# A change to a kernel

A Trainium2 kernel in raw Bass. Each change is traced through the code before it is run; then its result is given, and at the end why.

## The inputs

From the reference program:

~~~python
D_MODEL = 1024
BATCH = 1
SEQ = 1024
DEPTH = 2
GRID_W = 64
CTX_LEN = 256
RET_HEADS = 8
RET_DK = 64
RET_DV = 64
QK_WIDTH = RET_HEADS * RET_DK
RET_WIDTH = RET_HEADS * RET_DV
CONV_CH = 512
CONV_WIDTH = 31
MIX_WIDTH = RET_WIDTH + CONV_CH
D_FF = 4 * D_MODEL
CHUNK = 128
ROPE_BASE = 10000.0
LN_EPS = 1e-5
DEEPNORM_ALPHA = (2 * DEPTH) ** 0.25
DEEPNORM_BETA = (8 * DEPTH) ** -0.25
Q_OFF = 0
K_OFF = Q_OFF + QK_WIDTH
V_OFF = K_OFF + QK_WIDTH
G_OFF = V_OFF + RET_WIDTH
A_OFF = G_OFF + RET_WIDTH
B_OFF = A_OFF + CONV_CH
IN_WIDTH = B_OFF + CONV_CH
kernel_name = 'hybrid_retention_conformer_dit'
_drawn_inputs = setup_inputs
def setup_inputs(seed: int = 0) -> dict:
    key = jax.random.key(seed)
    ks = jax.random.split(key, 22)
    f32 = jnp.float32
    def nrm(k, shape, s):
        return jax.random.normal(k, shape, f32) * s
    base_rate = jnp.log(-jnp.log1p(-(2.0 ** (-5.0 - jnp.arange(RET_HEADS, dtype=f32)))))
    v_scale = jnp.ones((IN_WIDTH,), f32).at[V_OFF:G_OFF].set(DEEPNORM_BETA)
    return {
        'x': nrm(ks[0], (BATCH, SEQ, D_MODEL), 1.0),
        'c': nrm(ks[1], (BATCH, D_MODEL), 1.0),
        'ctx': nrm(ks[2], (BATCH, CTX_LEN, D_MODEL), 1.0),
        'c_ctx': nrm(ks[3], (D_MODEL,), 1.0),
        'w_ada': nrm(ks[4], (DEPTH, D_MODEL, 6 * D_MODEL), 0.5 * D_MODEL ** -0.5),
        'b_ada': nrm(ks[5], (DEPTH, 6 * D_MODEL), 0.01),
        'w_in': nrm(ks[6], (DEPTH, D_MODEL, IN_WIDTH), D_MODEL ** -0.5) * v_scale,
        'ret_log_rate_fwd': base_rate + nrm(ks[7], (DEPTH, RET_HEADS), 0.1),
        'ret_log_rate_bwd': base_rate + nrm(ks[8], (DEPTH, RET_HEADS), 0.1),
        'ret_gn_w': 1.0 + nrm(ks[9], (DEPTH, RET_WIDTH), 0.02),
        'ret_gn_b': nrm(ks[10], (DEPTH, RET_WIDTH), 0.02),
        'conv_w': nrm(ks[11], (DEPTH, CONV_WIDTH, CONV_CH), CONV_WIDTH ** -0.5),
        'conv_b': nrm(ks[12], (DEPTH, CONV_CH), 0.02),
        'conv_ln_w': 1.0 + nrm(ks[13], (DEPTH, CONV_CH), 0.02),
        'conv_ln_b': nrm(ks[14], (DEPTH, CONV_CH), 0.02),
        'w_out': nrm(ks[15], (DEPTH, MIX_WIDTH, D_MODEL), DEEPNORM_BETA * MIX_WIDTH ** -0.5),
        'ln1_w': 1.0 + nrm(ks[16], (DEPTH, D_MODEL), 0.02),
        'ln1_b': nrm(ks[17], (DEPTH, D_MODEL), 0.02),
        'w_ff1': nrm(ks[18], (DEPTH, D_MODEL, D_FF), D_MODEL ** -0.5),
        'w_ff2': nrm(ks[19], (DEPTH, D_FF, D_MODEL), DEEPNORM_BETA * D_FF ** -0.5),
        'ln2_w': 1.0 + nrm(ks[20], (DEPTH, D_MODEL), 0.02),
        'ln2_b': nrm(ks[21], (DEPTH, D_MODEL), 0.02),
    }
def setup_inputs(seed=0):
    import zlib
    import numpy as np
    out = dict(_drawn_inputs(seed))
    spreads = {}
    factors = {'b_ada': 6.312,
     'ret_log_rate_fwd': 22.648,
     'ret_log_rate_bwd': 22.712,
     'ret_gn_w': 41.925,
     'ret_gn_b': 41.938,
     'conv_b': 8.0,
     'conv_ln_w': 34.129,
     'conv_ln_b': 34.402}
    for name, (base, spread) in spreads.items():
        noise = np.random.default_rng([zlib.crc32(name.encode()), seed]).standard_normal(out[name].shape)
        drawn = base * np.exp(spread * noise) if base else spread * noise
        out[name] = jnp.asarray(drawn.astype(out[name].dtype))
    for name, factor in factors.items():
        out[name] = (out[name] * factor).astype(out[name].dtype)
    return out
~~~

## The kernel

This version passes the check below. Parts that the changes do not touch are left out, as marked.

~~~python
from contextlib import ExitStack
import numpy as np
import concourse.bass as bass
from concourse import mybir
from concourse.alu_op_type import AluOpType as ALU
F32 = mybir.dt.float32
F32R = mybir.dt.float32r
ACT = mybir.ActivationFunctionType
AX = mybir.AxisListType
P = 128
D = 1024
KT = D // P
DEPTH = 2
CTX_TILES, LAT_TILES = 2, 8
NT = CTX_TILES + LAT_TILES
NTOK = NT * P
HEADS, DK = 8, 64
PAIRS = HEADS // 2
CONV = 512
TAPS = 31
REACH = TAPS // 2
# ... lines 22 to 27 left out
UNIT = 1024
BLK = 256
NBLK = FF // BLK
RING = 6
IN_UNITS, OUT_UNITS = 24, 8
LAYER_UNITS = IN_UNITS + OUT_UNITS + 4 * NBLK
UT = REACH + CTX_TILES * P + 2 * REACH + LAT_TILES * P + REACH
def tiles_of(layer):
    return list(range(0 if layer < DEPTH - 1 else CTX_TILES, NT))
# ... lines 37 to 58 stand in the diff
    rows = []
# ... lines 60 to 70 stand in the diff
                plan += [("ada_bias_load", g) for g, half in ada[:2 * ADA_BUFS] if half]
        now = ready[:1] if ready and ready[0] in scored else []
        if n < len(steps):
            for p, t in now:
                plan.append(("values", p, t))
# ... lines 76 to 79 left out
        else:
# ... lines 81 to 89 left out
            if ada and not evacs:
                plan.append(("ada", *ada[0]))
                g, half = ada.pop(0)
                if half:
                    rows.append(g)
            for p, t in now:
                plan.append(("values", p, t))
                valued.add(ready.pop(0))
        while evacs and evacs[0] <= n:
# ... lines 99 to 104 stand in the diff
        while posts and k < 2 and evac_at.get(posts[0], n) < n:
            kind, p, t = steps[posts[0]]
# ... lines 107 to 124 stand in the diff
    i = np.arange(P, dtype=f)
    dist = i[None, :] - i[:, None]
    cols = np.stack([-(i + 1), -(P - i), -(P - 1 - i), -i], axis=1)
    inv = np.power(f(10000.0), -(np.arange(DK // 4, dtype=f) / f(DK // 4))).astype(f)
# ... lines 129 to 134 left out
    rope = rope.reshape(NT, P, 2, DK // 2).transpose(1, 0, 2, 3)
    const = np.concatenate([np.eye(P, dtype=f), -np.maximum(dist, 0), -np.maximum(-dist, 0), cols], axis=1)
    return {"const_cols": np.ascontiguousarray(const, dtype=f),
            "const_rope": np.ascontiguousarray(rope, dtype=f)}
# ... lines 139 to 145 stand in the diff
        1: "kdec_done mask_arg mask_exp zero_set",
        2: "dec_op one_added",
# ... lines 148 to 151 left out
    }
    counts = {name: k for k, names in each.items() for name in names.split()}
# ... lines 154 to 161 stand in the diff
        counts[name] = q_tiles
    for name in "qd_done sd_done score_done prob_done val_done comb_a comb_b comb_done".split():
        counts[name] = ret_steps
# ... lines 165 to 171 left out
def build(nc, x, c, ctx, c_ctx, w_ada, b_ada, w_in, rate_f, rate_b, gn_w, gn_b, conv_w, conv_b,
          cln_w, cln_b, w_out, ln1_w, ln1_b, w_ff1, w_ff2, ln2_w, ln2_b, const_cols, const_rope, out):
    es = ExitStack()
    with es:
# ... lines 176 to 183 left out
        cv_d = nc.dram_tensor("conv_columns", (DEPTH, 4, P, NTOK), F32, kind="Internal").ap()
        x_d = nc.dram_tensor("residual_rows", (LAT_TILES * P, D), F32, kind="Internal").ap()
# ... lines 186 to 188 left out
        x_hi, x_lo = x_hl[:, 0], x_hl[:, 1]
# ... lines 190 to 211 left out
        ident = keep(P)
# ... lines 213 to 219 left out
        cw = keep(4, TAPS)
        cb = keep(4)
# ... lines 222 to 231 left out
        X = work[:, XA:YA].rearrange("p (t d) -> p t d", d=D)
        m = carver(XA, WORK)
        v_sb = m(NT, P)
        qk_t = m(NT, 2, P)
        kv_u = m(NT, 2, DK)
        state = m(NT, 2, DK)
        u_t = m(2, UT)
        acc = m(NTOK)
# ... lines 240 to 242 left out
        qk_rot = m(2, 2 * P)
        rot_tmp = m(2 * P)
        v_dec = m(2 * P)
# ... lines 246 to 248 left out
        q_diag = diag_both[:, 0:4 * P].rearrange("p (a b) -> p a b", a=2)
# ... lines 250 to 257 stand in the diff
        y = carver(YA, WORK)
# ... lines 259 to 271 left out
        ada_w = [plain[:, i % 2, :, (i // 2) * 512:(i // 2) * 512 + 512] for i in range(ADA_BUFS)]
# ... lines 273 to 280 stand in the diff
        cond_in, cond_ready = sem("cond_in"), sem("cond_ready")
# ... lines 282 to 287 left out
        S = {name: sem(name) for name in counts}
        S.update({name: [sem(f"{name}{i}") for i in range(2)] for name in pairs})
        def counted_before(l):
            base = {name: 0 for name in S}
            for before in range(l):
                for part in layer_counts(before):
                    for name, count in part.items():
                        base[name] += count
# ... lines 296 to 312 stand in the diff
            if u < OUT_UNITS:
                k = 2 * (u % 4)
                src = w_out[l, k * P:(k + 2) * P, (u // 4) * 512:(u // 4 + 1) * 512]
                return [(slice(0, UNIT), src.rearrange("(k p) n -> p k n", p=P))]
            u -= OUT_UNITS
            return mlp_unit_parts(l, u // 4, u % 4)
        def mlp_unit_parts(l, b, s):
            if s < 2:
                src = w_ff1[l, :, bass.ds(b * BLK + s * P, P)].rearrange("(k p) n -> p k n", p=P)
            else:
                src = w_ff2[l, bass.ds(b * BLK + (s - 2) * P, P), :]
            return [(slice(0, UNIT), src)]
        def fetch(act, parity, parts):
            for cols, src in parts:
# ... lines 327 to 329 left out
                act.dma_start(dst, src).then_inc(raw_in[parity], 32 // len(parts))
        def slot(s, part):
            if s < 4:
                return (w_hi, w_lo)[part][:, s, :]
            return (h_hi, h_lo)[part][:, :, :].rearrange("p a b -> p (a b)")[:, (s - 4) * UNIT:(s - 3) * UNIT]
        def mlp_slot(place):
            return (place + 2) % 4
# ... lines 337 to 349 stand in the diff
                if l:
                    eng.wait_ge(S["y_done"], BEFORE[l - 1]["y_done"] + 2 * len(tiles_of(l - 1)) * NBLK)
            elif u < n_in:
                unit_released(eng, l, u - RING)
            else:
                unit_released(eng, l, {0: n_in - 6, 1: n_in - 5, 2: n_in - 2, 3: n_in - 1}[u - n_in])
        def split_high(act, l, u, following):
# ... lines 357 to 359 left out
            nc.scalar.activation(slot(slot_of(u), 0), raw[:, un % 2, :], ACT.Copy).then_inc(w_high, 1)
# ... lines 361 to 377 left out
        def project(pe, l, u0, t, out_ps, first_tile, last_tile, done):
            cols = slice(t * P, (t + 1) * P)
            for k in range(KT):
                u = u0 + k // 2
                if first_tile and k % 2 == 0:
                    pe.wait_ge(w_ready, l * LAYER_UNITS + u + 1)
                wc = slice((k % 2) * 512, (k % 2) * 512 + 512)
                s = slot_of(u)
                mm = three_passes(out_ps, x_hi[:, k, cols], x_lo[:, k, cols], slot(s, 0)[:, wc], slot(s, 1)[:, wc],
                                  k == 0, k == KT - 1)
                if last_tile and k in (1, 3, 5):
                    mm.then_inc(w_used, 1)
            mm.then_inc(done, 1)
# ... lines 391 to 441 left out
        def conv_ranges(l):
            lat = 2 * REACH + CTX_TILES * P
            runs = [(CTX_TILES * P, 512, lat), (CTX_TILES * P + 512, 512, lat + 512)]
            return ([(0, CTX_TILES * P, 0)] if l < DEPTH - 1 else []) + runs
        def row_of(l, p, t):
            T = tiles_of(l)
# ... lines 448 to 450 left out
        def _(sp):
# ... lines 452 to 486 left out
            for l in range(DEPTH):
# ... lines 488 to 501 left out
                steps, plan = PLANS[l]
                q = 0
                R = len(conv_ranges(l))
                for a in plan:
                    if a[0] == "evac" and steps[a[1]][0] == "Q":
                        _, p, t = steps[a[1]]
                        sp.wait_ge(S["evac_q"], s0["evac_q"] + q + 1)
                        sp.dma_start(g_d[l, t * P:(t + 1) * P, p * P:(p + 1) * P], g_out[:, q % 2, :]).then_inc(S["g_st"][q % 2], 16)
                        q += 1
                    if a[0] == "values":
                        _, p, t = a
                        r = row_of(l, p, t)
# ... lines 514 to 525 stand in the diff
                ada_stored(ada_all - ADA_LATE)
                for par in range(2):
                    sp.wait_ge(S["g_st"][par], s0["g_st"] + 16 * (NT * PAIRS // 2))
                    sp.wait_ge(S["o_st"][par], s0["o_st"] + 16 * (n * PAIRS // 2))
                sp.wait_ge(S["cv_st"], s0["cv_st"] + 64)
                def residual(j):
# ... lines 532 to 535 left out
                    if l:
                        src = x_d[(t - CTX_TILES) * P:(t - CTX_TILES + 1) * P, :]
                    elif t < CTX_TILES:
                        src = ctx[0, t * P:(t + 1) * P, :]
                    else:
                        src = x[0, (t - CTX_TILES) * P:(t - CTX_TILES + 1) * P, :]
# ... lines 542 to 582 left out
        def _(pe):
# ... lines 584 to 587 left out
            def transpose_step(l, which, j):
                s0, base = BEFORE[l], N_IN0 * which
                t0, n, k = in_chunks(l, which)[j]
# ... lines 591 to 595 left out
                for i in range(n):
                    mm = nc.tensor.transpose(tr_bank(which, j)[:, i * P:(i + 1) * P], X[:, t0 + i, k * P:(k + 1) * P], ident)
                mm.then_inc(S["tr_in"], 1)
            pe.wait_ge(ada_row, ADA_FIRST)
            for l in range(DEPTH):
# ... lines 601 to 618 stand in the diff
                pe.wait_ge(S["split_in"], s0["split_in"] + N_IN0)
                pe.wait_ge(S["zero_set"], s0["zero_set"] + 1)
# ... lines 621 to 652 stand in the diff
                        pe.wait_ge(S["qd_done"], s0["qd_done"] + r + 1)
                        if r:
                            pe.wait_ge(S["prob_done"], s0["prob_done"] + r)
                        nc.tensor.matmul(ps_sc[:, 0:2 * P], qk_t[:, t, 1, :], q_diag[:, r % 2, :], start=True, stop=True).then_inc(S["score_done"], 1)
                    elif a[0] == "values":
                        _, p, t = a
                        r = row_of(l, p, t)
                        pe.wait_ge(S["prob_done"], s0["prob_done"] + r + 1)
                        pe.wait_ge(S["sd_done"], s0["sd_done"] + r + 1)
                        if r:
                            pe.wait_ge(S["comb_b"], s0["comb_b"] + r)
                        for h in range(2):
                            nc.tensor.matmul(ps_o[:, h * DK:(h + 1) * DK], probs[:, r % 2, h * P:(h + 1) * P], v_sb[:, t, h * DK:(h + 1) * DK], start=True, stop=True)
                        nc.tensor.matmul(ps_o[:, P:3 * P], qk_t[:, t, 0, :], s_diag[:, r % 2, :], start=True, stop=True).then_inc(S["val_done"], 1)
                    elif a[0] == "ada":
                        _, g, half = a
# ... lines 669 to 674 stand in the diff
                        pe.wait_ge(S["cv_in"][st % 2], s0["cv_in"] + 16 * (st // 2 + 1))
# ... lines 676 to 690 stand in the diff
                    if j >= 0:
# ... lines 692 to 696 left out
                    if 0 <= j < n:
# ... lines 698 to 703 left out
                        for k in range(KT):
                            mm = nc.tensor.transpose(ps_m[k // 4][:, (k % 4) * P:(k % 4 + 1) * P], X[:, T[j], k * P:(k + 1) * P], ident)
# ... lines 706 to 712 left out
                chunks = chunks_of(l)
                HB, YB, NY = 2 * len(chunks), 2 * n, share_banks(l)
                u0 = l * LAYER_UNITS + IN_UNITS + OUT_UNITS
                def hidden(b, ci, first):
                    t0, nt = chunks[ci]
# ... lines 718 to 761 left out
        def _(act):
# ... lines 763 to 769 left out
            def load(l, u):
                split_high(act, l, u, next_unit(l, u))
            def modulate_step(l, which, j):
                s0, base = BEFORE[l], N_IN0 * which
                t0, n, k = in_chunks(l, which)[j]
# ... lines 775 to 780 left out
            for l in range(DEPTH):
# ... lines 782 to 784 left out
                for j in range(N_IN0):
                    if j % 5 == 0 and j < 20:
                        load(l, j // 5)
                    modulate_step(l, 0, j)
                if l:
# ... lines 790 to 796 stand in the diff
                    if a[0] == "load":
                        load(l, a[1])
                    elif a[0] == "masks":
# ... lines 800 to 807 left out
                        for h in range(2):
                            rows64 = slice(h * DK, (h + 1) * DK)
                            last = nc.scalar.activation(c_dec[rows64, :, :], decay[rows64, :, h::2], ACT.Exp, scale=-float(P))
# ... lines 811 to 813 left out
                    elif a[0] == "ada_load":
                        if a[1] % ADA_TAIL < ADA_BUFS:
                            act.wait_ge(S["proj_done"], s0["proj_done"] + len(steps) - NT + a[2])
# ... lines 817 to 819 left out
                    elif a[0] == "ada_bias_load":
                        act.wait_ge(S["proj_done"], s0["proj_done"] + len(steps))
                        if a[1] % ADA_TAIL >= ADA_BUFS:
                            act.wait_ge(ada_row, a[1] - ADA_BUFS + 1)
                        ada_bias_load(act, a[1])
# ... lines 825 to 837 stand in the diff
                                act.wait_ge(S["rot_done"], s0["rot_done"] + 2 * (q - 1))
                            nc.scalar.activation(qk_raw[:, q % 2, :], ps[:, 0:2 * P], ACT.Copy).then_inc(S["qk_ready"], 1)
                            if p:
                                act.wait_ge(S["vdec_done"], s0["vdec_done"] + q - NT + 1)
                                if t in T:
                                    act.wait_ge(S["val_done"], s0["val_done"] + row_of(l, p - 1, t) + 1)
                            nc.scalar.activation(v_sb[:, t, :], ps[:, 2 * P:3 * P], ACT.Copy).then_inc(S["v_ready"], 1)
                            if q >= 2:
                                act.wait_ge(S["g_st"][q % 2], s0["g_st"] + 16 * (q // 2))
                            nc.scalar.activation(g_out[:, q % 2, :], ps[:, 3 * P:4 * P], ACT.Copy).then_inc(S["evac_q"], 1)
# ... lines 848 to 874 stand in the diff
                        last.then_inc(S["qd_done"], 1)
                    elif a[0] == "values":
                        _, p, t = a
                        r = row_of(l, p, t)
                        act.wait_ge(S["scan_op"], s0["scan_op"] + 2 * NT * (p + 1))
                        if r >= 2:
                            act.wait_ge(S["val_done"], s0["val_done"] + r - 1)
                        for h in range(2):
                            r64 = slice(h * DK, (h + 1) * DK)
                            last = nc.scalar.activation(s_diag[r64, r % 2, h * P:(h + 1) * P].rearrange("p (a b) -> p a b", b=DK), state[r64, t, :, :], ACT.Copy)
                        last.then_inc(S["sd_done"], 1)
# ... lines 886 to 1002 left out
                        nc.gpsimd.tensor_tensor(dst[:, :, :, 0], dst[:, :, :, 0], tmp[:, :, :, 0], ALU.subtract).then_inc(S["rot_done"], 1)
                        nc.gpsimd.tensor_tensor(dst[:, :, :, 1], dst[:, :, :, 1], tmp[:, :, :, 1], ALU.add).then_inc(S["rot_done"], 1)
# ... lines 1005 to 1065 left out
        def _(dve):
# ... lines 1067 to 1086 left out
                nc.vector.tensor_tensor(x_lo[:, k, cols], m32, x_hi[:, k, cols].bitcast(F32), ALU.subtract).then_inc(S["split_in"], 1)
# ... lines 1088 to 1097 left out
            def ln_weight(l, j, ln, ln_rows):
                if by_vector(ln, j):
                    dve.wait_ge(S[ln + "_act"], BEFORE[l][ln + "_act"] + j + 1)
                    xt = X[:, tiles_of(l)[j], :]
                    nc.vector.tensor_tensor(xt, xt, ln_rows[:, 0, :], ALU.mult).then_inc(S[ln + "_x"], 1)
            for l in range(DEPTH):
# ... lines 1104 to 1106 left out
                nc.vector.tensor_scalar(modc[:, 1, :, :], modc[:, 1, :, :], 1.0, None, ALU.add).then_inc(S["one_added"], 1)
# ... lines 1108 to 1111 left out
                nc.vector.memset(u_t[:, :, 0:REACH], 0.0)
                mid = REACH + CTX_TILES * P
# ... lines 1114 to 1133 stand in the diff
                        dve.wait_ge(S["rope_in"], s0["rope_in"] + 32)
                        dve.wait_ge(S["dec_op"], s0["dec_op"] + 2)
                        nc.vector.tensor_scalar(k_dec, k_dec_raw, K_SCALE, None, ALU.mult).then_inc(S["kdec_done"], 1)
                        link(nc.vector.tensor_scalar(ident_s, ident, K_SCALE, None, ALU.mult))
                        for h in range(HEADS):
                            link(nc.vector.tensor_scalar(masks[:, h, :], dist[:, 1, :], decay[:, 1, h:h + 1], None, ALU.mult))
                            last = nc.vector.scalar_tensor_tensor(masks[:, h, :], dist[:, 0, :], decay[:, 0, h:h + 1], masks[:, h, :], ALU.mult, ALU.add)
                            if h < HEADS - 1:
                                link(last)
                        last.then_inc(S["mask_arg"], 1)
# ... lines 1144 to 1158 left out
                    elif a[0] == "scores":
                        _, p, t = a
# ... lines 1161 to 1164 left out
                        nc.vector.tensor_tensor(probs[:, r % 2, :], ps_sc[:, 0:2 * P], masks[:, 2 * p:2 * p + 2, :].rearrange("p a b -> p (a b)"), ALU.mult).then_inc(S["prob_done"], 1)
                    elif a[0] == "values":
                        _, p, t = a
# ... lines 1168 to 1172 left out
                        nc.vector.tensor_tensor(inter.rearrange("p (a e) -> p a e", e=DK), ps_o[:, P:3 * P].rearrange("p (a e) -> p a e", e=DK),
                                                q_dec[:, 2 * p:2 * p + 2, :].rearrange("p a b -> p (a b)").unsqueeze(2).to_broadcast([P, 4, DK]), ALU.mult).then_inc(S["comb_a"], 1)
                        dve.wait_ge(S["comb_a"], s0["comb_a"] + r + 1)
                        nc.vector.tensor_tensor(by_dir[:, :, 0, :], ps_o[:, 0:P].rearrange("p (h e) -> p h e", h=2),
                                                by_dir[:, :, 0, :], ALU.add).then_inc(S["comb_b"], 1)
                        dve.wait_ge(S["comb_b"], s0["comb_b"] + r + 1)
                        if r >= 2:
                            dve.wait_ge(S["o_st"][r % 2], s0["o_st"] + 16 * (r // 2))
# ... lines 1181 to 1203 stand in the diff
                        ps = banks[4 + par]
                        o = X[:, t, 0:512].rearrange("p (h e) -> p h e", h=HEADS)
# ... lines 1206 to 1210 left out
                        nc.vector.tensor_scalar(mv[:, par, 1:2], mv[:, par, 1:2], EPS, None, ALU.add).then_inc(S["cn_var"], 1)
# ... lines 1212 to 1333 left out
~~~

## The check

Each version is built for the chip and then run in the instruction-level simulator with its race detector on. The run must end, and the outputs must be finite and agree with the reference within bounds. A version can fail by a data race, a semaphore race, a deadlock, NaN or inf, wrong values, a read of memory that it has not written, or a refusal by the build. The simulator fills memory that was never written with NaN and refuses most reads of bytes that still belong to an earlier tile.

## Change 1, to the kernel above

~~~diff
--- before.py
+++ after.py
@@ -37,22 +37,28 @@
 def chunks_of(layer):
     lat = [(CTX_TILES, 4), (CTX_TILES + 4, 4)]
     return ([(0, CTX_TILES)] if layer < DEPTH - 1 else []) + lat
-GROUPS = [("AB", 0), ("Q", 0), ("Q", 1), ("AB", 1), ("Q", 2), ("Q", 3)]
-TAPS_STEP = 3
+GROUPS = [("AB", 0), ("AB", 1), ("Q", 0), ("AB", 2), ("Q", 1), ("AB", 3), ("Q", 2), ("Q", 3)]
+UNIT_OF = {group: sum(2 if kind == "AB" else 4 for kind, _ in GROUPS[:i]) for i, group in enumerate(GROUPS)}
+PROJ_BANKS = 3
 ADA_BUFS = 4
 ADA_FIRST, ADA_TAIL = 12, 6
 ADA_LATE = 2
 def mix_in_plan(layer):
     tiles = tiles_of(layer)
+    runs = len(chunks_of(layer))
     steps = []
-    first_of = {}
     for kind, i in GROUPS:
-        first_of[kind, i] = len(steps)
-        steps += [(kind, i, t) for t in (tiles if kind == "AB" else range(NT))]
-    group_of = [GROUPS.index((kind, i)) for kind, i, _ in steps]
-    sizes = [group_of.count(g) for g in range(len(GROUPS))]
-    starts = [group_of.index(g) for g in range(len(GROUPS))]
-    plan, evacs, posts, ready = [], list(range(len(steps))), list(range(len(steps))), []
+        if kind == "AB":
+            steps += [(half, i, r) for r in range(runs) for half in "BA"]
+        else:
+            steps += [(kind, i, t) for t in range(NT)]
+    def last_step(u):
+        group = max((g for g in GROUPS if UNIT_OF[g] <= u), key=UNIT_OF.get)
+        kind = group[0] if group[0] == "Q" else "BA"[u - UNIT_OF[group]]
+        return max(n for n, st in enumerate(steps) if st[:2] == (kind, group[1]))
+    loads = [(u, 0 if u < RING else last_step(u - RING)) for u in range(4, IN_UNITS + 4)]
+    group_end = {last_step(UNIT_OF[g] + (1 if g[0] == "AB" else 3)) for g in GROUPS}
+    plan, evacs, posts, ready = [], list(range(len(steps))), [i for i, st in enumerate(steps) if st[0] == "Q"], []
     scored, valued, scanned, evac_at, taps = set(), set(), set(), {}, []
     n = 0
     ada = [(g, half) for g in range(ADA_FIRST + ADA_TAIL * layer, ADA_FIRST + ADA_TAIL * (layer + 1) - ADA_LATE) for half in range(2)]
@@ -60,11 +66,9 @@
     while n < len(steps) or posts or len(valued) < PAIRS * len(tiles) or ada or rows:
         if n < len(steps):
             plan.append(("proj", n))
-            g, j = group_of[n], n - starts[group_of[n]]
-            if j in (2, 5):
-                plan.append(("load", 4 * (g + 1) + (j == 5)))
-            if j == sizes[g] - 1:
-                plan += [("load", 4 * (g + 1) + 2), ("load", 4 * (g + 1) + 3)]
+            for k in range(2 if n in group_end else 1):
+                if loads and loads[0][1] <= n:
+                    plan.append(("load", loads.pop(0)[0]))
             if steps[n][:2] == GROUPS[-1] and steps[n][2] in (5, 9):
                 plan += [("ada_load", g, 4 if steps[n][2] == 5 else 8) for g, half in ada[:2 * ADA_BUFS] if half and g % ADA_BUFS // 2 == (steps[n][2] == 9)]
             if n == len(steps) - 1:
@@ -99,6 +103,10 @@
             kind, p, t = steps[evacs[0]]
             if kind == "Q" and p and t in tiles and (p - 1, t) not in valued:
                 break
+            if kind == "A":
+                assert all(ct > p - 2 for ct, _ in taps)
+                if t == runs - 1:
+                    taps.append((p, 0))
             plan.append(("evac", evacs[0]))
             evac_at[evacs.pop(0)] = n
         k = 0
@@ -107,18 +115,21 @@
             plan.append(("post", posts.pop(0)))
             k += 1
             if t == NT - 1:
-                if kind == "Q":
-                    plan.append(("scan", p))
-                    assert not p or all((p - 1, u) in valued for u in tiles)
-                    ready += [(p, u) for u in tiles]
-                else:
-                    taps += [(p, a, min(a + TAPS_STEP, 2 * TAPS)) for a in range(0, 2 * TAPS, TAPS_STEP)]
-        if taps:
-            plan.append(("taps", *taps.pop(0)))
+                plan.append(("scan", p))
+                assert not p or all((p - 1, u) in valued for u in tiles)
+                ready += [(p, u) for u in tiles]
+        pace = 3 if runs < 3 or n >= len(steps) or steps[n][0] != "Q" else 2
+        while taps and pace:
+            ct, a = taps.pop(0)
+            b = min(a + pace, TAPS)
+            plan.append(("taps", ct, a, b))
+            pace -= b - a
+            if b < TAPS:
+                taps.insert(0, (ct, b))
         if n == 3:
             plan.append(("masks",))
         n += 1
-    assert not taps
+    assert not taps and not loads
     return steps, plan
 def shape_constants():
     f = np.float32
@@ -139,7 +150,7 @@
 def layer_counts(l):
     n = len(tiles_of(l))
     runs = len(chunks_of(l))
-    conv_tiles, q_tiles, ret_steps = 2 * n, PAIRS * NT, PAIRS * n
+    conv_steps, q_tiles, ret_steps = 4 * runs, PAIRS * NT, PAIRS * n
     t_in, t_mlp = (1 + runs if l else runs) * KT, runs * KT
     hidden, shares = 2 * runs * NBLK, 2 * n * NBLK
     each = {
@@ -154,8 +165,8 @@
     counts.update(
         x_in=0 if l else 32, small_in=96, mod2_in=64, conv_in=80, rope_in=32, rows_in=96, gate_in=64, gate2_in=64, cv_st=64,
         tr_in=t_in + t_mlp, hi_in=t_in + t_mlp, mod_in=t_in + t_mlp, split_in=t_in + t_mlp, gn_aff=2 * n,
-        proj_done=conv_tiles + q_tiles, post_done=conv_tiles + q_tiles, post_evac=conv_tiles + q_tiles,
-        sig_done=conv_tiles, glu_done=conv_tiles, conv_op=4 * TAPS * runs, scan_op=2 * NT * PAIRS,
+        proj_done=2 * conv_steps + q_tiles, post_done=q_tiles, post_evac=q_tiles,
+        sig_done=conv_steps, glu_done=conv_steps, conv_op=4 * TAPS * runs, scan_op=2 * NT * PAIRS,
         rot_part=4 * q_tiles, rot_done=2 * q_tiles,
         z_done=2 * n, z_read=2 * n)
     for name in "qk_ready v_ready evac_q vdec_done u_done u_evac".split():
@@ -250,8 +261,7 @@
         s_diag = diag_both[:, 4 * P:].rearrange("p (a b) -> p a b", a=2)
         inter = m(2 * P)
         o_out = m(2, P)
-        sig = m(2 * P)
-        u_sb = m(2, 2 * P)
+        sig = m(512)
         dist = inter.rearrange("p (a b) -> p a b", b=P)
         ident_s = o_out[:, 0, :]
         mod32 = carver(YA + 4096, WORK)(2, 512)
@@ -273,8 +283,10 @@
         ada_b = [plain[0:2, 0, 2 * i:2 * i + 2, 2 * 512:NTOK] for i in range(ADA_BUFS)]
         ada_o = [plain[0:2, 1, 2 * i:2 * i + 2, 2 * 512:NTOK] for i in range(2)]
         banks = [es.enter_context(nc.psum_tensor(f"bank{i}", [P, 512], F32)) for i in range(8)]
-        ps_proj = banks[0:4]
-        ps_tr, ps_u, ps_sc, ps_o = banks[4:8]
+        ps_proj = banks[0:PROJ_BANKS]
+        ps_tr, ps_u = banks[4][:, 0:2 * P], banks[4][:, 2 * P:]
+        ps_sc, ps_o = banks[5][:, 0:2 * P], banks[6]
+        ps_conv = [banks[5][:, 2 * P:], banks[3][:, :], banks[7][:, :]]
         raw_in = [sem(f"raw_in{i}") for i in range(2)]
         w_high, w_ready, w_used = sem("w_high"), sem("w_ready"), sem("w_used")
         const_in, half_set = sem("const_in"), sem("half_set")
@@ -296,17 +308,19 @@
             return base
         BEFORE = [counted_before(l) for l in range(DEPTH)]
         PLANS = [mix_in_plan(l) for l in range(DEPTH)]
+        def group_of_unit(u):
+            return max((g for g in GROUPS if UNIT_OF[g] <= u), key=UNIT_OF.get)
         def unit_parts(l, u):
             if u < IN_UNITS:
-                kind, i = GROUPS[u // 4]
+                kind, i = group = group_of_unit(u)
+                if kind == "AB":
+                    at = (5, 4)[u - UNIT_OF[group]] * 512 + i * P
+                    return [(slice(0, UNIT), w_in[l, :, at:at + P].rearrange("(k p) n -> p k n", p=P))]
                 parts = []
                 for kk in range(2):
-                    k = 2 * (u % 4) + kk
+                    k = 2 * (u - UNIT_OF[group]) + kk
                     w = w_in[l, k * P:(k + 1) * P, :]
-                    if kind == "Q":
-                        src = w[:, 0:4 * 512].rearrange("p (s c) -> p s c", s=4)[:, :, i * P:(i + 1) * P]
-                    else:
-                        src = w[:, 4 * 512:].rearrange("p (s c) -> p s c", s=2)[:, :, i * 2 * P:(i + 1) * 2 * P]
+                    src = w[:, 0:4 * 512].rearrange("p (s c) -> p s c", s=4)[:, :, i * P:(i + 1) * P]
                     parts.append((slice(kk * 512, kk * 512 + 512), src))
                 return parts
             u -= IN_UNITS
@@ -337,13 +351,21 @@
         def slot_of(u):
             return u % RING if u < IN_UNITS + OUT_UNITS else mlp_slot(u - IN_UNITS - OUT_UNITS)
         def unit_released(eng, l, u):
-            s0, g = BEFORE[l], u // 4
-            if u % 4 < 3:
-                eng.wait_ge(w_used, (3 * 8 * l) + 3 * g + u % 4 + 1)
-            elif u < IN_UNITS:
-                eng.wait_ge(S["proj_done"], s0["proj_done"] + 1 + max(n for n, st in enumerate(PLANS[l][0]) if GROUPS.index(st[:2]) == g))
+            s0 = BEFORE[l]
+            if u < IN_UNITS:
+                kind, i = group = group_of_unit(u)
+                part = u - UNIT_OF[group]
+                if kind == "Q" and part < 3:
+                    eng.wait_ge(w_used, 18 * l + 3 * i + part + 1)
+                else:
+                    last_use = ("Q" if kind == "Q" else "BA"[part], i)
+                    eng.wait_ge(S["proj_done"], s0["proj_done"] + 1 + max(n for n, st in enumerate(PLANS[l][0]) if st[:2] == last_use))
             else:
-                eng.wait_ge(S["z_done"], s0["z_done"] + (g - 5) * len(tiles_of(l)))
+                g, part = (u - IN_UNITS) // 4, u % 4
+                if part < 3:
+                    eng.wait_ge(w_used, 18 * l + 12 + 3 * g + part + 1)
+                else:
+                    eng.wait_ge(S["z_done"], s0["z_done"] + (g + 1) * len(tiles_of(l)))
         def slot_free(eng, l, u):
             n_in = IN_UNITS + OUT_UNITS
             if u < RING:
@@ -514,12 +536,11 @@
                         sp.wait_ge(S["comb_done"], s0["comb_done"] + r + 1)
                         sp.dma_start(o_d[l, t * P:(t + 1) * P, p * P:(p + 1) * P], o_out[:, r % 2, :]).then_inc(S["o_st"][r % 2], 16)
                     if a[0] == "taps":
-                        _, h, a0, a1 = a
-                        for ct in range(2):
-                            if a0 <= (ct + 1) * TAPS - 1 < a1:
-                                sp.wait_ge(S["conv_op"], s0["conv_op"] + (h * 2 + ct + 1) * TAPS * R)
-                                c0 = conv_ranges(l)[0][0]
-                                sp.dma_start(cv_d[l, 2 * h + ct, :, c0:], acc[:, c0:]).then_inc(S["cv_st"], 16)
+                        _, ct, a0, a1 = a
+                        if a1 == TAPS:
+                            sp.wait_ge(S["conv_op"], s0["conv_op"] + (ct + 1) * TAPS * R)
+                            c0 = conv_ranges(l)[0][0]
+                            sp.dma_start(cv_d[l, ct, :, c0:], acc[:, c0:]).then_inc(S["cv_st"], 16)
                     if a[0] == "ada_row":
                         ada_store(a[1])
                 ada_all = ADA_FIRST + ADA_TAIL * (l + 1)
@@ -601,18 +622,32 @@
                 s0, T = BEFORE[l], tiles_of(l)
                 n = len(T)
                 steps, plan = PLANS[l]
-                qn = [sum(st[0] == "Q" for st in steps[:i]) for i in range(len(steps) + 1)]
+                qn, bs, as_ = ([sum(st[0] == kind for st in steps[:i]) for i in range(len(steps) + 1)] for kind in "QBA")
                 def project_step(i):
                     kind, p, t = steps[i]
-                    g = GROUPS.index((kind, p))
-                    project(pe, l, 4 * g, t, ps_proj[i % 4][:, :], i == 0 or steps[i - 1][:2] != steps[i][:2],
-                            i + 1 == len(steps) or steps[i + 1][:2] != steps[i][:2], S["proj_done"])
+                    out_ps = ps_proj[i % PROJ_BANKS]
+                    if kind == "Q":
+                        project(pe, l, UNIT_OF["Q", p], t, out_ps[:, :], t == 0, t == NT - 1, S["proj_done"])
+                        return
+                    u = UNIT_OF["AB", p] + "BA".index(kind)
+                    t0, nt = chunks_of(l)[t]
+                    s, cols = slot_of(u), slice(t0 * P, (t0 + nt) * P)
+                    if t == 0:
+                        pe.wait_ge(w_ready, l * LAYER_UNITS + u + 1)
+                    for k in range(KT):
+                        if kind == "B" and p == 0:
+                            chunk = t + (1 if l else 0)
+                            pe.wait_ge(S["split_in"], s0["split_in"] + KT * chunk + k + 1)
+                        wc, o = slice(k * P, (k + 1) * P), out_ps[:, 0:nt * P]
+                        nc.tensor.matmul(o, slot(s, 0)[:, wc], x_hi[:, k, cols], start=k == 0, stop=False)
+                        nc.tensor.matmul(o, slot(s, 0)[:, wc], x_lo[:, k, cols], start=False, stop=False)
+                        mm = nc.tensor.matmul(o, slot(s, 1)[:, wc], x_hi[:, k, cols], start=False, stop=k == KT - 1)
+                    mm.then_inc(S["proj_done"], 1)
                 if l:
                     pe.wait_ge(S["y_read"], s0["y_read"])
                 for j in range(2 * KT):
                     transpose_step(l, 0, j)
-                pe.wait_ge(S["split_in"], s0["split_in"] + 2 * KT)
-                for i in range(4):
+                for i in range(PROJ_BANKS):
                     project_step(i)
                     for j in range(2 * KT + 4 * i, min(2 * KT + 4 * i + 4, N_IN0)):
                         transpose_step(l, 0, j)
@@ -621,32 +656,29 @@
                 for a in plan:
                     if a[0] == "proj":
                         i = a[1]
-                        if i < 4:
+                        if i < PROJ_BANKS:
                             continue
-                        if steps[i - 4][0] == "Q":
-                            pe.wait_ge(S["evac_q"], s0["evac_q"] + qn[i - 3])
+                        j = i - PROJ_BANKS
+                        if steps[j][0] == "Q":
+                            pe.wait_ge(S["evac_q"], s0["evac_q"] + qn[j + 1])
+                        elif steps[j][0] == "B":
+                            pe.wait_ge(S["sig_done"], s0["sig_done"] + bs[j + 1])
                         else:
-                            pe.wait_ge(S["glu_done"], s0["glu_done"] + i - 3 - qn[i - 3])
+                            pe.wait_ge(S["glu_done"], s0["glu_done"] + as_[j + 1])
                         project_step(i)
                     elif a[0] == "post":
-                        i = a[1]
-                        kind, p, t = steps[i]
-                        if i:
-                            pe.wait_ge(S["post_evac"], s0["post_evac"] + i)
-                        if kind == "AB":
-                            pe.wait_ge(S["glu_done"], s0["glu_done"] + i - qn[i] + 1)
-                            src = u_sb[:, (i - qn[i]) % 2, :]
-                        else:
-                            pe.wait_ge(S["rot_done"], s0["rot_done"] + 2 * (qn[i] + 1))
-                            src = qk_rot[:, qn[i] % 2, :]
+                        q = qn[a[1]]
+                        if q:
+                            pe.wait_ge(S["post_evac"], s0["post_evac"] + q)
+                        pe.wait_ge(S["rot_done"], s0["rot_done"] + 2 * (q + 1))
+                        src = qk_rot[:, q % 2, :]
                         for h in range(2):
                             mm = nc.tensor.transpose(ps_tr[:, h * P:(h + 1) * P], src[:, h * P:(h + 1) * P], ident)
                         mm.then_inc(S["post_done"], 1)
-                        if kind == "Q":
-                            pe.wait_ge(S["vdec_done"], s0["vdec_done"] + qn[i] + 1)
-                            if qn[i]:
-                                pe.wait_ge(S["u_evac"], s0["u_evac"] + qn[i])
-                            nc.tensor.matmul(ps_u[:, 0:2 * P], src[:, P:2 * P], v_dec, start=True, stop=True).then_inc(S["u_done"], 1)
+                        pe.wait_ge(S["vdec_done"], s0["vdec_done"] + q + 1)
+                        if q:
+                            pe.wait_ge(S["u_evac"], s0["u_evac"] + q)
+                        nc.tensor.matmul(ps_u[:, 0:2 * P], src[:, P:2 * P], v_dec, start=True, stop=True).then_inc(S["u_done"], 1)
                     elif a[0] == "scores":
                         _, p, t = a
                         r = row_of(l, p, t)
@@ -669,6 +701,7 @@
                         if g % ADA_TAIL == 0 and not half:
                             pe.wait_ge(S["evac_q"], s0["evac_q"] + NT * PAIRS)
                         ada_products(pe, g, half)
+                chunks = chunks_of(l)
                 ps_c, ps_z, ps_m = banks[4:6], banks[2:4], banks[0:2]
                 for st in range(n + 3):
                     if st < n:
@@ -676,15 +709,15 @@
                         if st >= 2:
                             pe.wait_ge(S["cnorm"], s0["cnorm"] + st - 1)
                         elif st == 0:
-                            pe.wait_ge(S["post_evac"], s0["post_evac"] + len(steps))
+                            pe.wait_ge(S["post_evac"], s0["post_evac"] + NT * PAIRS)
                             pe.wait_ge(S["u_evac"], s0["u_evac"] + NT * PAIRS)
+                            pe.wait_ge(S["prob_done"], s0["prob_done"] + n * PAIRS)
+                            pe.wait_ge(S["comb_b"], s0["comb_b"] + n * PAIRS)
+                            pe.wait_ge(S["conv_op"], s0["conv_op"] + 4 * TAPS * len(chunks))
                         for ct in range(4):
                             mm = nc.tensor.transpose(ps_c[st % 2][:, ct * P:(ct + 1) * P], cv_in[:, st % 2, ct, :], ident)
                         mm.then_inc(S["cvt_done"], 1)
                         if st < ADA_LATE:
-                            if st == 0:
-                                pe.wait_ge(S["prob_done"], s0["prob_done"] + n * PAIRS)
-                                pe.wait_ge(S["comb_b"], s0["comb_b"] + n * PAIRS)
                             for half in range(2):
                                 ada_products(pe, ADA_FIRST + ADA_TAIL * (l + 1) - ADA_LATE + st, half)
                     j = st - 3
@@ -790,7 +823,7 @@
                     act.wait_ge(x_st, 32)
                 act.wait_ge(S["split_in"], s0["split_in"] + N_IN0)
                 steps, plan = PLANS[l]
-                qn = [sum(st[0] == "Q" for st in steps[:i]) for i in range(len(steps) + 1)]
+                qn, bs, as_ = ([sum(st[0] == kind for st in steps[:i]) for i in range(len(steps) + 1)] for kind in "QBA")
                 R = len(conv_ranges(l))
                 act.wait_ge(S["zero_set"], s0["zero_set"] + 1)
                 for a in plan:
@@ -825,13 +858,15 @@
                     elif a[0] == "evac":
                         i = a[1]
                         kind, p, t = steps[i]
-                        ps = ps_proj[i % 4]
+                        ps = ps_proj[i % PROJ_BANKS]
+                        if kind == "A":
+                            continue
                         act.wait_ge(S["proj_done"], s0["proj_done"] + i + 1)
-                        if kind == "AB":
-                            ab = i - qn[i]
-                            if ab:
-                                act.wait_ge(S["glu_done"], s0["glu_done"] + ab)
-                            nc.scalar.activation(sig, ps[:, 2 * P:4 * P], ACT.Sigmoid).then_inc(S["sig_done"], 1)
+                        if kind == "B":
+                            if bs[i]:
+                                act.wait_ge(S["glu_done"], s0["glu_done"] + bs[i])
+                            w = chunks_of(l)[t][1] * P
+                            nc.scalar.activation(sig[:, 0:w], ps[:, 0:w], ACT.Sigmoid).then_inc(S["sig_done"], 1)
                         else:
                             q = qn[i]
                             if q >= 2:
@@ -848,27 +883,22 @@
                     elif a[0] == "post":
                         i = a[1]
                         kind, p, t = steps[i]
-                        act.wait_ge(S["post_done"], s0["post_done"] + i + 1)
-                        if kind == "AB":
-                            if p:
-                                act.wait_ge(S["conv_op"], s0["conv_op"] + 2 * TAPS * R)
-                            at = REACH + t * P + (2 * REACH if t >= CTX_TILES else 0)
-                            nc.scalar.activation(u_t[:, :, at:at + P], ps_tr[:, 0:2 * P].rearrange("p (a b) -> p a b", b=P), ACT.Copy).then_inc(S["post_evac"], 1)
-                        else:
-                            nc.scalar.activation(qk_t[:, t, :, :], ps_tr[:, 0:2 * P].rearrange("p (a b) -> p a b", b=P), ACT.Copy).then_inc(S["post_evac"], 1)
-                            act.wait_ge(S["u_done"], s0["u_done"] + qn[i] + 1)
-                            if p:
-                                act.wait_ge(S["scan_op"], s0["scan_op"] + 2 * NT * p)
-                            for h in range(2):
-                                r64 = slice(h * DK, (h + 1) * DK)
-                                last = nc.scalar.activation(kv_u[r64, t, :, :], ps_u[r64, h * P:(h + 1) * P].rearrange("p (a b) -> p a b", b=DK), ACT.Copy)
-                            last.then_inc(S["u_evac"], 1)
+                        q = qn[i]
+                        act.wait_ge(S["post_done"], s0["post_done"] + q + 1)
+                        nc.scalar.activation(qk_t[:, t, :, :], ps_tr.rearrange("p (a b) -> p a b", b=P), ACT.Copy).then_inc(S["post_evac"], 1)
+                        act.wait_ge(S["u_done"], s0["u_done"] + q + 1)
+                        if p:
+                            act.wait_ge(S["scan_op"], s0["scan_op"] + 2 * NT * p)
+                        for h in range(2):
+                            r64 = slice(h * DK, (h + 1) * DK)
+                            last = nc.scalar.activation(kv_u[r64, t, :, :], ps_u[r64, h * P:(h + 1) * P].rearrange("p (a b) -> p a b", b=DK), ACT.Copy)
+                        last.then_inc(S["u_evac"], 1)
                     elif a[0] == "scores":
                         _, p, t = a
                         r = row_of(l, p, t)
                         if r >= 2:
                             act.wait_ge(S["score_done"], s0["score_done"] + r - 1)
-                        act.wait_ge(S["post_evac"], s0["post_evac"] + 1 + steps.index(("Q", p, t)))
+                        act.wait_ge(S["post_evac"], s0["post_evac"] + p * NT + t + 1)
                         for h in range(2):
                             r64 = slice(h * DK, (h + 1) * DK)
                             last = nc.scalar.activation(q_diag[r64, r % 2, h * P:(h + 1) * P], qk_t[r64, t, 0, :], ACT.Copy)
@@ -1114,20 +1144,22 @@
                 nc.vector.memset(u_t[:, :, mid:mid + 2 * REACH], 0.0)
                 link(nc.vector.memset(u_t[:, :, UT - REACH:UT], 0.0))
                 steps, plan = PLANS[l]
-                qn = [sum(st[0] == "Q" for st in steps[:i]) for i in range(len(steps) + 1)]
+                qn, bs, as_ = ([sum(st[0] == kind for st in steps[:i]) for i in range(len(steps) + 1)] for kind in "QBA")
                 runs = conv_ranges(l)
                 R = len(runs)
                 F_ORDER = list(range(NT))
                 B_ORDER = [1, 0] + list(range(NT - 1, CTX_TILES - 1, -1))
                 for a in plan:
-                    if a[0] == "evac" and steps[a[1]][0] == "AB":
+                    if a[0] == "evac" and steps[a[1]][0] == "A":
                         i = a[1]
-                        ab = i - qn[i]
-                        dve.wait_ge(S["sig_done"], s0["sig_done"] + ab + 1)
-                        if ab >= 2:
-                            prev = [k for k in range(i) if steps[k][0] == "AB"][ab - 2]
-                            dve.wait_ge(S["post_done"], s0["post_done"] + prev + 1)
-                        nc.vector.tensor_tensor(u_sb[:, ab % 2, :], ps_proj[i % 4][:, 0:2 * P], sig, ALU.mult).then_inc(S["glu_done"], 1)
+                        _, ct, r = steps[i]
+                        t0, nt = chunks_of(l)[r]
+                        dve.wait_ge(S["proj_done"], s0["proj_done"] + i + 1)
+                        dve.wait_ge(S["sig_done"], s0["sig_done"] + as_[i] + 1)
+                        if ct >= 2:
+                            dve.wait_ge(S["conv_op"], s0["conv_op"] + (ct - 1) * TAPS * R)
+                        at = REACH + t0 * P + (2 * REACH if t0 >= CTX_TILES else 0)
+                        nc.vector.tensor_tensor(u_t[:, ct % 2, at:at + nt * P], ps_proj[i % PROJ_BANKS][:, 0:nt * P], sig[:, 0:nt * P], ALU.mult).then_inc(S["glu_done"], 1)
                     elif a[0] == "ada_row":
                         ada_bias(a[1])
                     elif a[0] == "masks":
@@ -1181,23 +1213,24 @@
                         nc.vector.tensor_tensor(o_out[:, r % 2, :].rearrange("p (h e) -> p h e", h=2), by_dir[:, :, 0, :],
                                                 by_dir[:, :, 1, :], ALU.add).then_inc(S["comb_done"], 1)
                     elif a[0] == "taps":
-                        _, h, a0, a1 = a
-                        if (h, a0) == (0, 0):
+                        _, ct, a0, a1 = a
+                        if (ct, a0) == (0, 0):
                             dve.wait_ge(S["conv_in"], s0["conv_in"] + 80)
                         if a0 == 0:
-                            dve.wait_ge(S["post_evac"], s0["post_evac"] + 1 + max(k for k, st in enumerate(steps) if st[:2] == ("AB", h)))
-                        for k in range(a0, a1):
-                            ct, tap = k // TAPS, k % TAPS
-                            if tap == 0 and h + ct:
-                                dve.wait_ge(S["cv_st"], s0["cv_st"] + 16 * (2 * h + ct))
+                            dve.wait_ge(S["glu_done"], s0["glu_done"] + (ct + 1) * R)
+                        for tap in range(a0, a1):
+                            if tap == TAPS - 1 and ct:
+                                dve.wait_ge(S["cv_st"], s0["cv_st"] + 16 * ct)
                             for r, (at, w, src) in enumerate(runs):
-                                taps_in = u_t[:, ct, src + tap:src + tap + w]
-                                wcol = cw[:, 2 * h + ct, tap:tap + 1]
+                                taps_in = u_t[:, ct % 2, src + tap:src + tap + w]
+                                wcol = cw[:, ct, tap:tap + 1]
+                                acc_ps = ps_conv[r - R][:, 0:w]
                                 if tap == 0:
-                                    nc.vector.tensor_scalar(acc[:, at:at + w], taps_in, wcol, cb[:, 2 * h + ct:2 * h + ct + 1], ALU.mult, ALU.add).then_inc(S["conv_op"], 1)
+                                    nc.vector.tensor_scalar(acc_ps, taps_in, wcol, cb[:, ct:ct + 1], ALU.mult, ALU.add).then_inc(S["conv_op"], 1)
                                 else:
-                                    dve.wait_ge(S["conv_op"], s0["conv_op"] + ((h * 2 * TAPS) + k) * R + r - R + 1)
-                                    nc.vector.scalar_tensor_tensor(acc[:, at:at + w], taps_in, wcol, acc[:, at:at + w], ALU.mult, ALU.add).then_inc(S["conv_op"], 1)
+                                    dve.wait_ge(S["conv_op"], s0["conv_op"] + (ct * TAPS + tap) * R + r - R + 1)
+                                    into = acc[:, at:at + w] if tap == TAPS - 1 else acc_ps
+                                    nc.vector.scalar_tensor_tensor(into, taps_in, wcol, acc_ps, ALU.mult, ALU.add).then_inc(S["conv_op"], 1)
                 for st in range(n + 3):
                     if st < n:
                         t, par = T[st], st % 2
~~~

### Trace

1. The hunks, in order.
 - Plan: GROUPS becomes AB0, AB1, Q0, AB2, Q1, AB3, Q2, Q3. `UNIT_OF` and `PROJ_BANKS = 3` are new, loads come from `last_step`, and posts cover only Q.
 - Taps: queued per ct, paced at 2 or 3.
 - Counts: `proj_done`, `post_done`, `post_evac`, `sig_done`, `glu_done`.
 - Buffers: `sig` becomes 512 wide and `u_sb` goes. PSUM: proj in banks 0-2; ps_tr and ps_u in bank 4; ps_sc in bank 5; ps_o in bank 6; ps_conv in bank 5 upper half, bank 3 and bank 7.
 - `unit_parts` and `unit_released` are rewritten.
 - SP: taps store per ct.
 - PE: channel-major A/B projection, Q-only posts, moved waits at the conv norm.
 - ACT: B evacuation by sigmoid, Q-only posts.
 - DVE: glu writes u_t directly; taps accumulate in PSUM.

2. Units and slots. UNIT_OF is AB0 0, AB1 2, Q0 4, AB2 8, Q1 10, AB3 14, Q2 16, Q3 20, a total of 24, which equals IN_UNITS. `w_used` per layer is 3 for each of 4 Q groups plus 3 for each of 2 out groups, which is 18. This matches `18 * l + 3 * i + part + 1` and `18 * l + 12 + 3 * g + part + 1`. AB units signal through `proj_done` at their last step. An AB source, `(k p) n -> p k n` with 128 columns, fills 8×128 = 1024, the same shape as the w_ff1 unit. This closes.

3. Do the loads arrive in time? Layer 0 has steps AB0 0-5, AB1 6-11, Q0 12-21, AB2 22-27, Q1 28-37, AB3 38-43, Q2 44-53, Q3 54-63. Units 4 and 5 load at n = 0 and 1, unit 6 at 4 and unit 7 at 5. Units 8 and 9 load at 10 and 11. Units 10-13 load from 21 to 23, before step 28. Units 16-19 load at 37-39, before 44. Units 22 and 23 load at 53, before Q3. Units 26 and 27 load at 63. Each load waits on a step no later than n, and PE's step n needs only evacuations of n-3 and earlier. No cycle shows.

4. Early projections. PE issues transposes 0-15, then steps 0, 1, 2 with four transposes after each. In layer 1, N_IN0 is 24 and B run 1 uses chunk 2, so it waits for `split_in` up to 24. Transposes 16-23 have been issued after steps 0 and 1, before step 2. A follows B on the same chunk. Later steps follow the full wait `S["split_in"], s0["split_in"] + N_IN0`. This closes.

5. sig and glu. B run 0 of ct 0 needs no glu; B step with `bs[i]` = 1 waits glu 1. DVE waits `proj_done` i+1 and `sig_done` as_[i]+1. PE reuses a B bank after `sig_done` bs[j+1] and an A bank after `glu_done` as_[j+1]. glu has one PSUM input and one SBUF input, which is legal. u_t positions are: run 0 at 15, width 256; run 1 at 15+256+30 = 301; run 2 at 813. Run 2 ends at 1325 and the pad completes UT 1340. Before ct 2 overwrites half 0, DVE waits `conv_op` of one full ct. This closes.

6. Taps pace. Layer 0 queues ct 0 at n = 5. About 21 taps are issued by n = 11 and 41 by n = 21, so ct 0 is finished before A2. About 79 are issued by n = 37, so ct 1 (62) is finished before A3. The last 27 taps finish near n = 57. The asserts hold.

7. Accumulation. Tap 1, run 0 waits (0·31+1)·R + 0 − R + 1 = 1, its own predecessor. Tap 30 writes SBUF acc after `cv_st` 16·ct; SP stores after (ct+1)·31·R. `scalar_tensor_tensor` has u_t in SBUF and acc_ps as its only PSUM tensor, fp32, so it is legal. For the next ct, tap 0 overwrites acc_ps after tap 30 has read it with no explicit wait; both are on DVE, whose queue is strict FIFO, and the Trainium skill warns only of read-after-write there. The danger of that write-after-read stays small.

8. Bank 4. Is PE's write kept off ACT's read? PE runs `mm.then_inc(S["post_done"], 1)` after the transposes into columns 0-255. It then waits `vdec_done` and, for q > 0, `u_evac` q, and writes `ps_u[:, 0:2 * P]`, columns 256-511 of the same bank. ACT, once `post_done` reaches q+1, reads `ps_tr.rearrange(...)` and increments `post_evac`. PE's ps_u matmul does not wait for `post_evac` q+1. At q = 0 there is no `u_evac` wait at all. So an ACT read and a PE write of bank 4, all quadrants, are unordered.
 The reverse pair is open as well. For q+1, PE waits `post_evac` q+1 and `rot_done` before transposing into ps_tr, while ACT may still be copying `ps_u[r64, ...]` into kv_u, since only the later matmul waits `u_evac`. The bytes are disjoint, but the Trainium skill's PSUM page states that different engines on one bank and quadrant collide even at disjoint columns, with no arbitration.

9. Bank 5. In layer 0 R = 3, so `ps_conv[0 - 3]` is `banks[5][:, 2 * P:]`. DVE reads and writes it on every tap. PE's scores write `ps_sc[:, 0:2 * P]` in bank 5 after `qd_done` and `prob_done` r; neither covers all of the taps. Q0 scores start after its scan near n = 22, while taps run until about 57. PE is therefore free to write bank 5 while DVE accumulates there. In layer 1 R = 2 uses only banks 3 and 7, so only bank 4 stays shared. Data bits are safe: the scores are single start/stop matmuls and DVE does not depend on written bits.

10. Remaining waits. At st 0 PE waits `post_evac`, `u_evac`, `prob_done`, `comb_b` and `conv_op` 4·31·R before taking banks 4, 5, 2 and 3, so reuse there is covered. The bank of `ada_products` is in left-out lines. `post_evac` as `p * NT + t + 1` matches the Q order of posts.

11. Forecast. Values, counts and plan trace correctly. The first unordered pair is at Q0's first post: ACT's ps_tr read against PE's ps_u write in bank 4, then scores against taps in bank 5. The bytes are disjoint, so a byte-only detector would let it through; a detector that includes bank conflicts would report it. The likeliest failure is a PSUM bank conflict, with passing as the alternative.

Verdict before the run: it fails with a data race (chance of passing: 45 in 100).

### Result

The version failed with a data race.

~~~text
PsumBankConflict: PSUM bank conflict (core 0): Activation READ(bank4) and the earlier PE WRITE(bank4) both use PSUM bank 4, partitions 0-31, and nothing orders them: the earlier instruction is PE instruction #515 and engine Activation is only synchronized with PE instructions through #514.
Prior Instruction I-1312 :  PE Matmult wait:S[vdec_done]>=1 out=[dt.float32@bank4_set+256:[[512, 128], [1, 256]]] in=[dt.float32@work_set+13960:[[17296, 128], [1, 256]], dt.float32@work_set+13320:[[17296, 128], [1, 128]]] start_tensor_calc=True stop_tensor_calc=True tile_size=(128, 128) tile_position=(0, 0)  update:S[u_done]++1
Current Instruction I-8209 : ACT Activation wait:S[post_done]>=1 out=[dt.float32@work_set+1936:[[17296, 128], [1, 256]]] in=[dt.float32@bank4_set:[[512, 128], [1, 256]], 0, 1, 0] func=ActivationFunctionType.Copy  update:S[post_evac]++1
~~~

## Trying a fix

Step 8 found this: PE #515 is q = 0's `ps_u` matmul, Activation the `ps_tr` copy, PE #514 the `post_done` transpose. Both orders in bank 4 need waits. Step 9's scores against taps in bank 5 need PE to wait for `conv_op`; DVE's scores item likely already waits `score_done`.

~~~diff
--- before.py
+++ after.py
@@ -654,6 +654,9 @@
                 pe.wait_ge(S["split_in"], s0["split_in"] + N_IN0)
                 pe.wait_ge(S["zero_set"], s0["zero_set"] + 1)
+                taps_before = 0
                 for a in plan:
-                    if a[0] == "proj":
+                    if a[0] == "taps":
+                        taps_before += a[3] - a[2]
+                    elif a[0] == "proj":
                         i = a[1]
                         if i < PROJ_BANKS:
@@ -671,4 +674,5 @@
                         if q:
                             pe.wait_ge(S["post_evac"], s0["post_evac"] + q)
+                            pe.wait_ge(S["u_evac"], s0["u_evac"] + q)
                         pe.wait_ge(S["rot_done"], s0["rot_done"] + 2 * (q + 1))
                         src = qk_rot[:, q % 2, :]
@@ -677,6 +681,5 @@
                         mm.then_inc(S["post_done"], 1)
                         pe.wait_ge(S["vdec_done"], s0["vdec_done"] + q + 1)
-                        if q:
-                            pe.wait_ge(S["u_evac"], s0["u_evac"] + q)
+                        pe.wait_ge(S["post_evac"], s0["post_evac"] + q + 1)
                         nc.tensor.matmul(ps_u[:, 0:2 * P], src[:, P:2 * P], v_dec, start=True, stop=True).then_inc(S["u_done"], 1)
                     elif a[0] == "scores":
@@ -684,4 +687,6 @@
                         r = row_of(l, p, t)
                         pe.wait_ge(S["qd_done"], s0["qd_done"] + r + 1)
+                        if l < DEPTH - 1:
+                            pe.wait_ge(S["conv_op"], s0["conv_op"] + taps_before * len(conv_ranges(l)))
                         if r:
                             pe.wait_ge(S["prob_done"], s0["prob_done"] + r)
~~~

Bank 4 now alternates: transposes, `ps_tr` copy, `ps_u` matmul, `kv_u` copies. In bank 5 each score follows every tap earlier in the plan, and later taps follow DVE's wait for that score. All new waits point at earlier plan items or the same post's first ACT copy, so no cycle shows. The counts of increments are unchanged. What remains is a fault hidden so far, such as the bank choice in the left-out `ada_products`; passing is more likely than not. Chance of passing: 70 in 100.

The patched version failed with a data race.

~~~text
RaceCondition: Single-core race (core 0)
WRITE(bank5) without proper synchronization with prior op READ(bank5) which is DVE instruction #180, but this WRITE is only synchronized with DVE instructions through #179.
Prior Instruction I-13253 : DVE TensorScalarPtr wait:S[conv_op]>=88 out=[dt.float32@work_set+9736:[[17296, 128], [1, 256]]] in=[dt.float32@work_set+7086:[[17296, 128], [1, 256]], dt.float32@work_set+250:[[17296, 128], [1, 1]], dt.float32@bank5_set+256:[[512, 128], [1, 256]]] op0=AluOpType.mult reverse0=False op1=AluOpType.add reverse1=False apply_transpose=False is_tensor_scalar_addr=False is_scalar_tensor_tensor=True is_tensor_tensor_scan=False negate_second_output=False  update:S[conv_op]++1
[cut]
~~~

### A second try, on top of the first

The bank 4 conflict is gone, and a fault it hid now shows; the first cause stands. The named read is tap 30, run 0 of `ct` 0: its wait is (0·31+30)·3+0−3+1 = 88, and it reads bank 5 from column 256. The message is cut before the writing instruction. An overlapping write without `conv_op` cover is tap 0, run 0 of `ct` 1, whose `tensor_scalar` into `acc_ps` waits on nothing of tap 30. DVE has by then waited only up to tap 29, run 2, count 90. Step 7 saw this pair and took queue order as enough. The change's move of the accumulator into reused PSUM columns set it off. Each tap 0 after `ct` 0 must wait for its own run's tap 30; banks 3 and 7 need it as well.

~~~diff
--- before.py
+++ after.py
@@ -1231,4 +1231,6 @@
                                 wcol = cw[:, ct, tap:tap + 1]
                                 acc_ps = ps_conv[r - R][:, 0:w]
+                                if tap == 0 and ct:
+                                    dve.wait_ge(S["conv_op"], s0["conv_op"] + ct * TAPS * R + r - R + 1)
                                 if tap == 0:
                                     nc.vector.tensor_scalar(acc_ps, taps_in, wcol, cb[:, ct:ct + 1], ALU.mult, ALU.add).then_inc(S["conv_op"], 1)
~~~

For `ct` 1, run 0 the wait is 93−2 = 91, exactly tap 30, run 0; runs 1 and 2 give 92 and 93. All counts come from earlier instructions of the same queue, so it cannot block, and both layers and all three banks are covered. Overwrites of `u_t` and `acc` already have waits. The remaining risk is a later conflict, in `ada_products` or the second layer, that this stop still hides. Chance of passing: 76 in 100.

The patched version passed the check.

The pass bears out the missing tap 0 wait. The patch cures the faults; it was not run on a chip. Scores in layer 0 give up overlapping with earlier taps, and posts their overlap inside bank 4. No run tested the bank 5 wait alone. It rests on left-out lines, in that DVE must wait `score_done` before the probs; the first try calls that likely and then states it flatly.

## Why change 1 failed

The rule behind the first message is the Trainium skill's PSUM page: two engines may not use one bank and quadrant at once, even at disjoint columns. Before the change `ps_tr, ps_u, ps_sc, ps_o = banks[4:8]` kept these tiles in separate banks, and the taps accumulated in SBUF.

The second rule is the detector's: a later DVE write does not count as ordered after an earlier DVE read by queue order alone. Before the change tap 0 waited for `cv_st`, which SP's store raised only after `conv_op` had counted the whole previous `ct`; the change moved that wait to tap 30.

A run on a chip could go wrong where the two bank 4 accesses overlap: the same page says colliding reads mostly return wrong data and the run ends with status 1004. For the second pair no such harm is shown: the VectorE queue is strict FIFO, and at least one other run of tap 30 lies between the read and the overwrite. The tap 0 wait may therefore do no more than satisfy the detector, while the bank 4 and bank 5 waits order accesses of different engines.

The trace in hindsight. The forecast was right. Step 8 decided it, and named the first message's pair and the missing `u_evac` wait at q = 0.

Step 7 saw the pair behind the second message, tap 30's read and the next tap 0's write of `acc_ps`, but judged it by the DVE queue. The detector does not accept that order, so the version held a second failure that step 11 leaves out.

One small count in step 6 is off: "The last 27 taps" left after AB3 should be 28. At the paces traced, 93 taps are done by n = 42, where ct 2 runs out; 3 follow at n = 43, and 28 more at two a step still end at n = 57. That timing also leans on left-out plan lines. Step 4's "four transposes after each" holds only for steps 0 and 1: with N_IN0 at 24 the range after step 2 is empty, as that step's own later sentence implies. Step 9's "reads and writes it on every tap" is loose: tap 0 only writes `acc_ps` and tap 30 only reads it. None of these bears on the forecast.

The result settles step 11's doubt: the detector counts bank conflicts between disjoint columns. Step 8's reverse pair and step 9's bank 5 conflict were never reported by a run; the patched version orders both.

To carry over. When a change puts two PSUM tiles into one bank, check every access of either tile against every access of the other by a different engine in the same quadrant, reads against reads included, and on every trip: the missing `post_evac` wait was absent for every q, not only where `if q:` skips `u_evac`. When it moves an accumulator, check too that the wait which guarded its first overwrite still stands before that overwrite.
